# A change to a kernel

A Trainium2 kernel in Tile. Each change is traced through the code before it is run; then its result is given, and at the end why.

## The inputs

From the reference program:

~~~python
D_MODEL = 1024
BATCH = 1
SEQ = 512
DEPTH = 2
N_MIXERS = 3
POOL_WINDOWS = (2, 4, 8, 16)
POOL_GROUPS = len(POOL_WINDOWS)
POOL_GROUP_DIM = D_MODEL // POOL_GROUPS
SGU_CHUNK = 128
SGU_WIDTH = D_MODEL
SGU_HEAD_DIM = 128
SGU_HEADS = SGU_WIDTH // SGU_HEAD_DIM
MLA_HEADS = 16
MLA_Q_LORA = 256
MLA_KV_LORA = 128
MLA_NOPE = 128
MLA_ROPE = 64
MLA_V = 128
ROPE_THETA = 10000.0
Q_BLOCK = 128
D_FF = 4 * D_MODEL
RMS_EPS = 1e-6
LN_EPS = 1e-5
MAX_POS_OFFSET = 4096
N_POOL_LAYERS = len(range(0, DEPTH, N_MIXERS))
N_SGU_LAYERS = len(range(1, DEPTH, N_MIXERS))
N_MLA_LAYERS = len(range(2, DEPTH, N_MIXERS))
kernel_name = 'hybrid_pool_sgu_mla_decoder'
~~~

The reference program's inputs, by name, type and shape:

~~~text
x: float32 [1, 512, 1024]
c: float32 [1, 1024]
positions: int32 [1, 512]
ada_w: float32 [2, 1024, 6144]
ada_b: float32 [2, 6144]
norm_mix_g: float32 [2, 1024]
norm_mlp_g: float32 [2, 1024]
pool_w: float32 [1, 4, 256, 256]
pool_scale: float32 [1, 1024]
sgu_w_in: float32 [1, 1024, 2048]
sgu_ln_g: float32 [1, 1024]
sgu_ln_b: float32 [1, 1024]
sgu_w_s: float32 [1, 8, 128, 128]
sgu_b_s: float32 [1, 8, 128]
sgu_w_out: float32 [1, 1024, 1024]
mla_w_dq_dkv: float32 [0, 1024, 448]
mla_q_norm_g: float32 [0, 256]
mla_kv_norm_g: float32 [0, 128]
mla_w_uq: float32 [0, 256, 3072]
mla_w_ukv: float32 [0, 128, 4096]
mla_w_o: float32 [0, 2048, 1024]
mlp_w1: float32 [2, 1024, 4096]
mlp_w2: float32 [2, 4096, 1024]
final_g: float32 [1024]
~~~

## The kernel

This version passes the check below. Parts that the changes do not touch are left out, as marked.

~~~python
from contextlib import ExitStack
import concourse.bass as bass
import concourse.tile as tile
from concourse import mybir
from concourse._compat import with_exitstack
F32 = mybir.dt.float32
F32R = mybir.dt.float32r
AF = mybir.ActivationFunctionType
ALU = mybir.AluOpType
PSUM = bass.MemoryType.PSUM
PE = mybir.EngineType.PE
P = 128
D = 1024
S = 512
KD = D // P
NT = S // P
HEADS = 8
RMS_EPS = 1e-6
# ... lines 19 to 28 stand in the diff
    return 24 * n + 2 * k
def c_sh(n, k):
    return 24 * n + 2 * k + 1
def c_g(n, k):
    return 24 * n + 16 + k
# ... lines 34 to 49 left out
def decoder_kernel(ctx: ExitStack, tc: tile.TileContext, xtok, vecs, rows, fgrow, ada0, adag, ada1, pool_w, w1s, w1f, w1b, w2, w_v, w_u, w_o, wsT, lnp, bs, out):
    nc = tc.nc
    V, A, G, T = nc.vector, nc.scalar, nc.gpsimd, nc.tensor
    ctx.enter_context(tc.manual_schedule(engines={PE}))
    big = ctx.enter_context(tc.tile_pool(name="big", bufs=1))
    w4 = ctx.enter_context(tc.tile_pool(name="w4", bufs=3))
    wts = ctx.enter_context(tc.tile_pool(name="wts", bufs=5))
    cp = ctx.enter_context(tc.tile_pool(name="cp", bufs=1))
    sm = ctx.enter_context(tc.tile_pool(name="sm", bufs=3))
    ps = ctx.enter_context(tc.tile_pool(name="ps", bufs=4, space=PSUM))
    xz = ctx.enter_context(tc.tile_pool(name="xz", bufs=4, space=PSUM))
    ALL = slice(None)
    tok = [slice(P * t, P * t + P) for t in range(NT)]
    def shift(pool, words):
        if words % LINE:
            pool.tile([P, words % LINE], F32, name="shift", tag=f"shift{len(shifts)}", bufs=1)
            shifts.append(words)
# ... lines 67 to 69 left out
    def bank(name, pool=None):
        pool = pool or ps
        return pool.tile([P, S], F32, name=name, tag="mm" if pool is ps else "xz")
# ... lines 73 to 77 left out
    G.memset(mhalf, -0.5)
    ident = cp.tile([P, P], F32, name="ident")
    G.memset(ident, 0.0)
    G.affine_select(out=ident, in_=ident, compare_op=ALU.not_equal, fill=1.0, base=0, pattern=[[-1, P]], channel_multiplier=1)
    mods = [cp.tile([P, 48], F32, name=f"mods{i}") for i in range(2)]
    scl = [[cp.tile([P, KD], F32, name=f"scl{i}{n}") for n in range(2)] for i in range(2)]
    late = []
    def slot(tag, shape, name, dt=F32):
        pool = big if tag in ("P0", "P1", "P2", "P3", "R0", "R1", "R2", "S6", "S7") else late[0]
        return pool.tile(shape, dt, name=name, tag=tag)
    def hparts(tags):
        return [slot(t, [P, 2, 2, S], "hb", F32R) for t in tags]
    h_ = hparts(["P0", "P1", "P2", "P3"])
    x_ = [slot(f"R{h}", [P, 2, D], f"x{h}") for h in range(2)]
# ... lines 92 to 99 stand in the diff
        return h_[k // 2][:, 0, k % 2, c], h_[k // 2][:, 1, k % 2, c]
    def H2(k, c):
        return h_[k // 2][:, 0, :, c], h_[k // 2][:, 1, :, c]
    shift(sm, 64)
    def mod(i, c):
        return mods[i][:, c : c + 1]
    def raw4(src, name="raw"):
        r = w4.tile([P, D], F32, name=name, tag="w4")
# ... lines 108 to 118 stand in the diff
            V.tensor_tensor(l[:, c], r[:, c], f32(h[:, c]), ALU.subtract)
        return h, l
    def cut(hl_, *ix):
        return hl_[0][ix], hl_[1][ix]
    def mm3(o, w, m, first, last, two={}, **kw):
        (wh, wl), (mh, ml) = w, m
        for q, (a, b) in enumerate(((wl, mh), (wh, ml), (wh, mh))):
            at = two.get(q)
            for c in (slice(0, at), slice(at, None)) if at else (ALL,):
                T.matmul(o[:, c], a, b[:, c], start=first and q == 0 and not c.start, stop=last and q == 2 and c.stop is None, **kw)
    def finish_mods(i, b, pm):
        V.tensor_tensor(mods[i][:, 2 * b : 2 * b + 2], pm, vec[:, V_ADAB + 48 * i + 2 * b : V_ADAB + 48 * i + 2 * b + 2], ALU.add)
        n, q = divmod(b, 12)
        if q < 8:
            g0 = (V_MIX, V_MLP)[n] + 8 * i + q
            V.scalar_tensor_tensor(scl[i][n][:, q : q + 1], mod(i, 2 * b), 1.0, vec[:, g0 : g0 + 1], ALU.add, ALU.mult)
    pmv = {}
# ... lines 136 to 145 stand in the diff
        return w4.tile([P, D], F32, name="ada", tag="w4")
    def ada_pair(i, b, src, tag):
        r = slot(tag, [P, 2, D], "ada")
        nc.sync.dma_start(r, src.rearrange("q p c -> p q c"))
        pm = sm.tile([P, 2], F32, name="pmv", tag="pmv")
        for j in range(2):
            V.scalar_tensor_tensor(r[:, j], r[:, j], 1.0, cb, ALU.mult, ALU.mult, accum_out=pm[:, j : j + 1])
        finish_mods(i, b, pm)
    dram = ctx.enter_context(tc.tile_pool(name="dram", bufs=1, space=bass.MemoryType.DRAM))
    def spread_cols(cols, name):
        po = bank("pb")[0:KD, 0:P]
        T.transpose(po, cols, ident)
        r = sm.tile([KD, P], F32, name="line", tag="line", bufs=1)
# ... lines 159 to 165 stand in the diff
        G.dma_start(xd[h], x_[h])
    def reload(h, tag):
        x_[h] = slot(tag, [P, 2, D], f"x{h}")
        nc.sync.dma_start(x_[h], xd[h])
    def power(v, n):
        r = sm.tile([P, n], F32, name="rr", tag=f"rr{n}")
        G.tensor_tensor(r, v, mhalf[:, 0:n], ALU.pow)
        return r
    def rsqrt(src, mul, eps, n):
        v = sm.tile([P, n], F32, name="rv", tag=f"rv{n}")
        V.tensor_scalar(v, src, mul, eps, ALU.mult, ALU.add)
        return power(v, n)
    with (
        tc.tile_pool(name="st", bufs=1) as st,
        tc.tile_pool(name="st2", bufs=2) as st2,
        tc.manual_schedule(engines={mybir.EngineType.DVE, mybir.EngineType.Activation, mybir.EngineType.SP}),
    ):
# ... lines 183 to 187 left out
        for g in range(4):
            G.memset(band[:, :, g], 1.0 / (2 << g))
        m = band.rearrange("p n g w -> p (n g) w")
        G.affine_select(out=m, in_=m, compare_op=ALU.is_ge, fill=0.0, base=0, pattern=[[0, 8], [1, W]], channel_multiplier=-1)
        for g in range(4):
            m = band[:, :, g]
            G.affine_select(out=m, in_=m, compare_op=ALU.is_ge, fill=0.0, base=(2 << g) - 1, pattern=[[0, 2], [-1, W]], channel_multiplier=1)
# ... lines 195 to 197 left out
        def edges():
            for g in range(4):
                win = 2 << g
                m = band[:, 0, g, : win - 1]
                V.scalar_tensor_tensor(m, edge[:, : win - 1], float(win), m, ALU.mult, ALU.mult)
            m = band.rearrange("p n g w -> p (n g) w")[:, :, 0:P]
            V.tensor_tensor(m, m, ident.unsqueeze(1).to_broadcast([P, 8, P]), ALU.subtract)
        ss = cp.tile([P, NT], F32, name="ss")
        sqs = {e: st.tile([P, D], F32, name=f"sq{j}") for j, e in enumerate((V, A))}
        def squares(out, t, c, on):
            j = sqs[on][:, 0 : c.stop - c.start]
            if on is A:
                A.activation(j, X(t)[:, c], AF.Square, scale=D**-0.5, accum_out=out)
            else:
                V.scalar_tensor_tensor(j, X(t)[:, c], 1.0 / D, X(t)[:, c], ALU.mult, ALU.mult, accum_out=out)
        ca = st.tile([P, KD], F32, name="ca")
        A.activation(ca, vec[:, V_C : V_C + KD], AF.Silu)
        cab = st.tile([P, KD, P], F32, name="cab")
        psb = st.tile([P, D], F32, name="psb")
        def busy(name, o, what=None):
            what = cab.rearrange("p k c -> p (k c)") if what is None else what
            n = min(256, what.shape[-1])
            for _ in range(BUSY.get(name, 0)):
                T.matmul(o[:, 0:n], ones, what[:, 0:n], start=True, stop=True)
        def spread_row(o, r, f):
            for n in range(2):
# ... lines 224 to 226 left out
                T.matmul(pc, ones[32 * r : 32 * r + 1, :], row[32 * r : 32 * r + 1, S * n : S * n + S], start=True, stop=True)
                A.activation(o[:, S * n : S * n + S], pc, f)
        bandr = st.tile([P, NT, 4, W], F32, name="bandr")
        rt = []
        def rms():
            v0 = sm.tile([P, NT], F32, name="rv4", tag="rv4")
            V.tensor_scalar(v0, ss, RMS_EPS, None, ALU.add)
            rt.append(power(v0, NT))
        def bands():
            for t in range(NT):
                A.activation(bandr[:, t], band[:, 1 if t else 0], AF.Copy, scale=rt[0][:, t : t + 1])
        slots = [(w4, "w4")] * 3 + [(wts, "wh"), (wts, "wl")] * 5
        tiles, taken, nslot = {}, {tag: [] for tag in ("w4", "wh", "wl")}, [0]
        queue = LOADS.split()
        pw = st.tile([P, KD, 256], F32, name="pw")
        def places(name):
            kind = name.rstrip("0123456789")
            if kind == "n" and int(name[1]) > 1:
                return slots[0:1]
            return [slots[(nslot[0] + j) % len(slots)] for j in range({"ag": 2, "m": 1, "gt": 1, "n": 1}.get(kind, 0))]
# ... lines 247 to 253 stand in the diff
                taken[tag].append(False)
                nslot[0] += kind != "n" or d[0] <= 1
            if kind == "x":
                for t in range(NT):
                    nc.sync.dma_start(X(t), xtok[t])
            elif kind == "pw":
                c = slice(2 * d[0], 2 * d[0] + 2)
                nc.sync.dma_start(pw[:, c], pool_w[:, c])
            elif kind == "raw":
                sweep_load(d[0])
        def loads():
            def free(pool, tag):
                bufs = 3 if pool is w4 else 5
                return len(taken[tag]) < bufs or taken[tag][-bufs]
            while queue and all(free(*at) for at in places(queue[0])):
                load(queue.pop(0))
        def take(name, j=0):
            r, tag, n = tiles.pop((name, j))
            taken[tag][n] = True
            return r
        def column(name, out):
            r = take(name)
            V.scalar_tensor_tensor(r, r, 1.0, cb, ALU.mult, ALU.mult, accum_out=out)
        b0 = st.tile([P, KD], F32, name="b0")
        pm4 = [sm.tile([P, 4], F32, name="pm4", tag=f"pm4{g}", bufs=1) for g in range(4)]
        pmg = [sm.tile([P, 2], F32, name="pmg", tag=f"pmg{g}", bufs=1) for g in range(4)]
        def m(g, j):
            column(f"m{g}{j}", pm4[g][:, j : j + 1])
        def fin(g):
            win = 2 << g
            c, k = slice(4 * g, 4 * g + 4), slice(2 * g, 2 * g + 2)
            V.tensor_tensor(mods[0][:, c], pm4[g], vec[:, V_ADAB + c.start : V_ADAB + c.stop], ALU.add)
            V.scalar_tensor_tensor(scl[0][0][:, k], mods[0][:, c.start : c.stop : 2], 1.0, vec[:, V_MIX + k.start : V_MIX + k.stop], ALU.add, ALU.mult)
            sh = mods[0][:, c.start + 1 : c.stop : 2]
            V.scalar_tensor_tensor(b0[:, k], sh, win * (1.0 / win), sh, ALU.mult, ALU.subtract)
# ... lines 289 to 339 left out
        def sums_of(g, t, on=A):
            squares(ssg[:, t, g : g + 1], t, slice(256 * g, 256 * g + 256), on)
        pxs = {}
        def turn(g):
# ... lines 344 to 365 left out
            r = st2.tile([P, D], F32, name="raw", tag="raw")
# ... lines 367 to 401 left out
        work = dict(
# ... lines 403 to 405 left out
            sq=lambda t, on=A: squares(ss[:, t : t + 1], t, slice(0, D), on),
            sm=sums_of, rms=rms, edge=edges, bandr=bands, m=m, n=n_, nf=n_fin, fin=fin, gm=gm, gt=gt, gc=gc, bc=bc, we=we,
            win=windows, pd=pooled, pr=product, ad=add, tn=turn, td=turned, s=lambda _: sum3(), tot=tot,
# ... lines 409 to 411 left out
        for op in WORK.split():
            on_v, op = op.endswith("V"), op.rstrip("V")
            kind, d = op.rstrip("0123456789"), [int(c) for c in op if c.isdigit()]
            work[kind](*d, *([V] if on_v else []))
# ... lines 416 to 418 left out
        for k in range(KD):
            norm_hi(k)
            if k + 1 < KD:
                queue += [n for n in (f"n{k + 1}0", f"raw{k + 1}", f"n{k + 1}1") if n not in LOADS]
# ... lines 423 to 434 left out
            if k == KD - 2:
                spill(0)
                spill(1)
            (xh, xl), (wh, wl) = H(k, ALL), wk[k][1:]
            fs = [slice(P * f, P * f + P) for f in range(SWEEP)]
            for f in range(EARLY):
                T.matmul(sweep[f], wl[:, fs[f]], xh, start=(k == 0), stop=False)
                T.matmul(sweep[f], wh[:, fs[f]], xh, start=False, stop=False)
            for f in range(EARLY):
                T.matmul(sweep[f], wh[:, fs[f]], xl, start=False, stop=(k == KD - 1))
# ... lines 445 to 452 stand in the diff
    first, half = slice(0, 256), slice(256, 512)
    def minus(o, p, q):
        V.tensor_tensor(o, p, q, ALU.subtract)
    def parts(o, a):
        A.activation(o[0], a, AF.Copy)
        V.tensor_tensor(o[1], a, f32(o[0]), ALU.subtract)
    class Sums:
        def __init__(self):
            self.of = {1: lambda k: H(k, first), 2: lambda k: H(4 + k, first), 4: lambda k: H(4 + k, half), 7: lambda k: H(k, half)}
        def step(self, n):
            def a(r, j):
                return h32[j][:, :, 256 * r : 256 * r + 256]
            def operand(m, tag):
                t = slot(tag, [P, 2, 4, 256], "as", F32R)
                self.of[m] = lambda k: (t[:, 0, k], t[:, 1, k])
                return t[:, 0], t[:, 1]
            if n == 0:
                minus(a(1, 0), a(1, 0), a(1, 1))
                parts(operand(5, "R2"), a(1, 0))
            elif n == 1:
                minus(a(1, 0), a(1, 0), a(0, 0))
                parts(operand(6, "R0"), a(1, 0))
            elif n == 2:
                V.tensor_tensor(a(0, 1), a(0, 1), a(1, 0), ALU.add)
                V.scalar_tensor_tensor(a(1, 0), a(1, 0), -1.0, a(1, 1), ALU.mult, ALU.subtract)
                parts(operand(3, "R1"), a(0, 1))
# ... lines 479 to 489 stand in the diff
            if at not in gs:
                gs[at] = slot(GS[4 * at[0] + 2 * r + j], [P, 2, 4, 256], "g")
            return gs[at][:, c % 2]
        def y(t, dh):
            if t // 2 not in ys:
                ys[t // 2] = slot(YS[t // 2], [P, 2, D], "y")
            return ys[t // 2][:, t % 2, S * dh : S * dh + S]
        def square(t):
            A.activation(t, t, AF.Square)
        def put(f, po):
            c, q = divmod(f, 8)
            j, p = divmod(q, 4)
            with tc.high_priority():
                for r in range(2):
                    A.activation(G_(c, r, j)[:, p], po[:, 256 * r : 256 * r + 256], AF.Relu)
        def squares(f):
            c, q = divmod(f, 8)
            j, p = divmod(q, 4)
            for r in range(2):
                square(G_(c, r, j)[:, p])
        def f_prep(u):
            return split(raw4(w1f[u - SWEEP]))
        def f_run(u, w):
            po = bank("po")
            wv = w[0].rearrange("p (k c) -> p k c", k=KD), w[1].rearrange("p (k c) -> p k c", k=KD)
            for k in range(KD):
                mm3(po, cut(wv, ALL, k), H(k, ALL), k == 0, k == KD - 1)
            put(u, po)
            squares(u)
        blks = {}
        def chain(c):
# ... lines 521 to 531 stand in the diff
                return blk(c, j, r, n)
            def add(o, r, n):
                G.dma_start(o, w1b[i, 2 * c + j, r, n], accum_op=ALU.add)
            t = b(0, 0)
            if m in (5, 6):
                V.tensor_tensor(t, t, b(*CHAIN[m]), ALU.add)
# ... lines 538 to 548 stand in the diff
            c, j, m = u
            banks = XS if m in IN_X else ZS
            start, stop = m in (1, 5, 2), m in (4, 3, 2)
            if start:
                banks[c, j] = bank(f"b{c}{j}{m}q", xz if m in IN_X else ps)
            po = banks[c, j].rearrange("p (a t) -> p a t", a=2)
            wv = w[0].rearrange("p (k c) -> p k c", k=4), w[1].rearrange("p (k c) -> p k c", k=4)
            for f in range(2):
                for k in range(4):
                    mm3(po[:, f], cut(wv, ALL, k, slice(P * f, P * f + P)), asums.of[m](k), start and f + k == 0, stop and f + k == 4, skip_group_check=True)
            r, n = TAKES[m]
            t = G_(c, r, j)[:, 2 * n : 2 * n + 2]
            with tc.high_priority():
                if m in (1, 6, 5):
                    A.activation(t, po, AF.Copy)
                elif m == 2:
                    V.tensor_tensor(t, t, po, ALU.add)
                elif m == 3:
                    V.tensor_tensor(t, po, t, ALU.subtract)
                elif m == 7:
                    V.tensor_tensor(t, t, po, ALU.subtract)
                else:
                    A.activation(t, po, AF.Relu)
            if m in (2, 3, 7):
                A.activation(t, t, AF.Relu)
            if m in (2, 3, 7, 4):
# ... lines 575 to 581 stand in the diff
                ts[c] = [slot(f"{TS[c]}{q}", [P, D], "bt") for q in range(2)]
            for q in range(2):
                nc.sync.dma_start(ts[c][q], piece(c, 0, 0, q))
        def piece(c, r, n, q):
            return w2[i, c, r, n][:, 2 * q : 2 * q + 2].rearrange("p a b -> p (a b)")
        def b_load(c):
            t = slot(XT[c % 2], [P, 2, D], "b")
# ... lines 589 to 594 stand in the diff
                return G_(c, r, j)
            a = {1: q(0, 0), 5: q(1, 0), 6: q(1, 0), 3: q(0, 0), 7: q(1, 0), 2: q(0, 1), 4: q(1, 1)}[m]
            if m == 5:
                minus(a, a, q(1, 1))
            elif m == 6:
                minus(a, a, q(0, 0))
            elif m == 3:
# ... lines 602 to 608 stand in the diff
            if m == 3 and c not in b2:
                b_load(c)
            nxt = {1: CHAIN[5], 5: CHAIN[6], 6: CHAIN[4], 3: (0, 1)}.get(m)
            w = []
            for q in range(2):
                r = raw4(piece(c, 1, 0, q)) if m == 2 else (b2 if m in (3, 7) else ts)[c][q]
                w.append(split(r))
                if nxt:
                    G.dma_start(r, piece(c, *nxt, q), accum_op=ALU.add)
# ... lines 618 to 640 stand in the diff
                    final(3, 0, 0, S, banks[1], None)
                else:
                    for n in range(2):
                        cs = slice(256 * n, 256 * n + 256)
                        for p in range(4):
                            wv = cut(w[p // 2], ALL, slice(S * (p % 2) + cs.start, S * (p % 2) + cs.stop))
                            mm3(banks[1][:, cs], cut(o, ALL, p, 1), wv, False, p == 3, skip_group_check=True)
                        final(3, 0, cs.start, 256, banks[1][:, cs], None)
                return
            if c < 3:
                return
            r, dh = TAKES[m]
            for hf in range(2):
                t = 2 * r + hf
                yt = y(t, dh)
# ... lines 656 to 683 stand in the diff
                continue
            if kind == "x":
                u()
                continue
            x = real.index(n)
# ... lines 689 to 710 stand in the diff
        s, cs = sums[t]
        A.activation(tmp, xt, AF.Square, scale=D**-0.5, accum_out=s[:, len(cs) : len(cs) + 1])
        cs.append(c0)
        if len(cs) == 2:
            V.tensor_scalar(s[:, 3:4], s[:, 0:1], s[:, 1:2], RMS_EPS, ALU.add, ALU.add)
        elif len(cs) == 3:
            V.tensor_tensor(s[:, 3:4], s[:, 3:4], s[:, 2:3], ALU.add)
    def rms(t):
        return power(sums.pop(t)[0][:, 3:4], 1)
    def normed(hf, i, n):
        xs = []
        x2 = slot(f"R{hf}", [P, 2, D], "xs") if n else None
        for r in range(2):
            t = x2[:, r] if n else w4.tile([P, D], F32, name="xs", tag="w4")
            A.activation(t, X(2 * hf + r), AF.Copy, scale=rms(2 * hf + r))
            xs.append(t)
        c = slice(256 * hf, 256 * hf + 256)
        if (i, n, hf) == (1, 0, 0):
            h_[:] = hparts(["S0", "S1", "S2", "S3"])
        if (i, n, hf) == (1, 1, 0):
            h32[:] = [slot(f"P{j}", [P, 4, S], "h32") for j in range(2)]
            h_[:] = hparts(["S0", "S1", "S2", "S3"])
        for k in range(0, KD, 2):
            px = bank("px")
# ... lines 735 to 780 stand in the diff
    v2 = [slot(f"P{r}", [P, 2, D], "v") for r in range(2)]
    vt = [v2[t // 2][:, t % 2].rearrange("p (a b) -> p a b", a=2) for t in range(NT)]
    lnt = [slot(f"T0{n}", [P, D], "lnt") for n in range(2)]
    wb = [slot(f"T1{n}", [P, HEADS, P], "wsbs") for n in range(2)]
    for n in range(2):
        nc.sync.dma_start(lnt[n], lnp[D * n : D * n + D].rearrange("(o a) -> o a", o=1).to_broadcast([P, D]))
    nc.sync.dma_start(wb[0], wsT)
    nc.sync.dma_start(wb[1], bs.rearrange("(o a b) -> o a b", o=1, a=HEADS).to_broadcast([P, HEADS, P]))
    G.affine_select(
        out=wb[0], in_=wb[0], compare_op=ALU.is_ge, fill=0.0, base=0, pattern=[[0, HEADS], [1, P]], channel_multiplier=-1
    )
    for ch in range(2):
        wv = blocks(w_v[ch])
        for hf in range(2):
            ts = (2 * hf, 2 * hf + 1)
            pos = {t: bank("po", xz) for t in ts}
            for k in range(KD):
# ... lines 798 to 804 stand in the diff
        v = vt[t]
        stt = sm.tile([P, 2, V.BN_STATS_DIM], F32, name="stt", tag="stt")
        for ch in range(2):
            V.bn_stats(stt[:, ch, :], v[:, ch])
        ag = sm.tile([P, V.BN_AGGR_DIM], F32, name="ag", tag="ag")
        V.bn_aggr(ag, stt)
        r = rsqrt(ag[:, 1:2], 1.0, LN_EPS, 1)
        V.tensor_scalar(v, v, ag[:, 0:1], r, ALU.subtract, ALU.mult)
        for n, op in ((0, ALU.mult), (1, ALU.add)):
            V.tensor_tensor(v, v, lnt[n].rearrange("p (a b) -> p a b", a=2), op)
    u, gt, wu = {}, {}, {}
    u4 = [slot(f"T2{n}", [P, 2, S], "u") for n in range(2)] + [slot("R0", [P, 4, S], "u")]
    ur, gt2 = {}, {}
    ex = [lambda: spread_cols(mods[1][:, c_g(0, 0) : c_g(0, 0) + KD], "gainm")]
    ex += [lambda q=q: ada_tile(1, q, ada1[8 + q], get4) for q in range(24, 40)]
    ex[0:0] = [lambda q=q: ada_tile(1, q, ada1[8 + q], get4) for q in range(16, 24)]
    def do_u(n):
        for q in range(n, min(n + 3, KD)):
            if q not in wu:
                if q % 2 == 0:
                    ur[q // 2] = slot(("R1", "R2")[q // 2 % 2], [P, 2, D], "ur")
                    nc.sync.dma_start(ur[q // 2], w_u[q : q + 2].rearrange("q p c -> p q c"))
                wu[q] = split(ur[q // 2][:, q % 2])
        po = bank("po")
        wv = wu[n][0].rearrange("p (k c) -> p k c", k=KD), wu[n][1].rearrange("p (k c) -> p k c", k=KD)
        for k in range(KD):
            mm3(po, cut(wv, ALL, k), H(k, ALL), k == 0, k == KD - 1)
        u[n] = u4[n // 2][:, n % 2] if n < 4 else u4[2][:, n - 4]
        A.activation(u[n], po, AF.Gelu)
        for _ in range(3):
            if ex:
                ex.pop(0)()
    def do_mix(hd):
        po = bank("po", xz)
        ch, c0 = hd // 4, P * (hd % 4)
        for t in range(NT):
            T.matmul(po[:, tok[t]], vt[t][:, ch, c0 : c0 + P], wb[0][:, hd], start=True, stop=True)
        p4 = po.rearrange("p (a b) -> p a b", a=4)
        V.tensor_tensor(p4, p4, wb[1][:, hd, :].unsqueeze(1).to_broadcast([P, 4, P]), ALU.add)
# ... lines 844 to 852 left out
    for dh in range(2):
# ... lines 854 to 856 left out
        for t, ks in ((0, range(early)), (1, range(early)), (0, range(early, KD)), (1, range(early, KD)), (2, range(KD)), (3, range(KD))):
            if t not in pos:
                pos[t] = bank("po", xz)
            for k in ks:
                mm3(pos[t], cut(gt[k], ALL, tok[t]), wo(k), k == 0, k == KD - 1)
            if KD - 1 in ks:
                gated(t, S * dh, S, pos[t])
                if ex:
                    ex.pop(0)()
                if dh == 1 and t == 2:
                    normed(0, 1, 1)
                    spill(0)
    fgb = []
    def load_fg():
        fgb.append(big.tile([P, D], F32, name="fgb", tag="cb"))
        nc.sync.dma_start(fgb[0], fgrow.rearrange("(o a) -> o a", o=1).to_broadcast([P, D]))
    def out_rows(t):
        r = rms(t)
        for j in range(2):
            c = slice(S * j, S * j + S)
            V.scalar_tensor_tensor(X(t)[:, c], X(t)[:, c], r, fgb[0][:, c], ALU.mult, ALU.mult)
            nc.sync.dma_start(out[t, :, j], X(t)[:, c])
    done = []
    def last1(t, dh, c0, n, src, y):
        gated(t, S * dh + c0, n, src, y)
        done.append(t)
# ... lines 883 to 887 left out
        if done.count(t) == 1:
            V.tensor_tensor(xt[:, S:D], xt[:, S:D], fgb[0][:, S:D], ALU.mult)
        elif done.count(t) == 2:
            V.tensor_tensor(xt[:, 0:256], xt[:, 0:256], fgb[0][:, 0:256], ALU.mult)
        else:
            r = rms(t)
            A.activation(xt[:, S:D], xt[:, S:D], AF.Copy, scale=r)
            nc.scalar.dma_start(out[t, :, 1], xt[:, S:D])
# ... lines 896 to 920 stand in the diff
        sh, sc, g = (8 * (3 * n + m) for m in range(3))
        for k in range(KD):
            tiles += [sc + k, sh + k]
        tiles += [g + k for k in range(KD)]
    return tiles
def _lay_out(inp):
    import numpy as np
    def f(name):
        return np.asarray(inp[name], dtype=np.float32)
    def cols(v):
        return v.reshape(-1, P).T
    def fmajor(w, ct):
        return w.reshape(KD, P, -1, ct).transpose(2, 1, 0, 3).reshape(-1, P, KD * ct)
    def halves(w):
        return w.reshape(4, 2, P, 2, S).transpose(3, 0, 2, 1, 4)
# ... lines 936 to 939 left out
    d["vecs"] = np.concatenate([cols(v) for v in (f("c"), adab, f("norm_mix_g"), f("norm_mlp_g"))], axis=1)
# ... lines 941 to 946 left out
    d["ada1"] = np.concatenate([v0[40:48], aw[1].transpose(1, 2, 0)])
    d["pool_w"] = f("pool_w")[0].reshape(8, P, 256).transpose(1, 0, 2)
    w1 = f("mlp_w1")
    d["w1s"] = w1[0].reshape(KD, P, -1)[:, :, 0 : P * SWEEP]
    d["w1f"] = fmajor(w1[0][:, P * SWEEP : D], P)
    d["w1b"] = w1.reshape(2, 2, 4, P, 8, 2, 256).transpose(0, 4, 1, 5, 3, 2, 6).reshape(2, 8, 2, 2, P, D)
    w2 = f("mlp_w2").reshape(2, 4, 2, 4, P, 2, S)
# ... lines 954 to 962 left out
def kernel(**inputs):
# ... lines 964 to 967 left out
    for name, a in _lay_out(inputs).items():
        arrays[f"in_{name}"] = a
        args.append(nc.dram_tensor(f"in_{name}", a.shape, mybir.dt.from_np(a.dtype), kind="ExternalInput").ap())
    args.append(nc.dram_tensor("out_0", (4, P, 2, S), F32, kind="ExternalOutput").ap())
# ... lines 972 to 976 left out
~~~

## The check

Each version is built for the chip and then run in the instruction-level simulator with its race detector on. The run must end, and the outputs must be finite and agree with the reference within bounds. A version can fail by a data race, a semaphore race, a deadlock, NaN or inf, wrong values, a read of memory that it has not written, or a refusal by the build. The simulator fills memory that was never written with NaN and refuses most reads of bytes that still belong to an earlier tile. Tile gives a tile its slot at its first write; tiles of one tag take their slots in the order in which the code first writes them, while other ready work may be reordered; a deadlock over slots is found when the kernel is built.

## Change 1, to the kernel above

~~~diff
--- before.py
+++ after.py
@@ -19,10 +19,10 @@
 LN_EPS = 1e-5
 SWEEP = 7
 LATE = 5
-PAD = 112
-BLK = 3
-EX = 6
-EXW, EXE = 8, 2.2
+UNDER = 16
+LEAD = 4
+EX = 12
+EXW, EXE, EXP, LAG, AHEAD = 3, 1.8, 61, 3, 5
 LINE = 128
 V_C, V_ADAB, V_MIX, V_MLP, V_N = 0, 8, 104, 120, 136
 def c_sc(n, k):
@@ -92,8 +92,7 @@
     slot("R2", [P, 8, 256], "pad")
     h32 = [slot(f"S{6 + j}", [P, 4, S], "h32") for j in range(2)]
     cb = big.tile([P, D], F32, name="cb", tag="cb")
-    gb = big.tile([P, D], F32, name="gb", tag="gb")
-    shift(big, 16)
+    gbs = [big.tile([P, D], F32, name="gb", tag="gb")]
     def X(t):
         return x_[t // 2][:, t % 2]
     def H(k, c):
@@ -108,11 +107,11 @@
         nc.sync.dma_start(r, src)
         return r
     def wtile(tag, dt=F32R):
-        return wts.tile([P, D], dt, name=tag, tag=tag)
-    def wpair():
-        return wtile("wh"), wtile("wl")
-    def split(r, n=1):
-        h, l = wpair()
+        return wts.tile([P, D + 64], dt, name=tag, tag=tag)
+    def wpair(at=0):
+        return tuple(wtile(tag)[:, at : at + D] for tag in ("wh", "wl"))
+    def split(r, n=1, at=0):
+        h, l = wpair(at)
         for q in range(n):
             c = slice(D // n * q, D // n * (q + 1))
             A.activation(h[:, c], r[:, c], AF.Copy)
@@ -136,10 +135,12 @@
     def ada_tile(i, t, src, get):
         r = get()
         nc.sync.dma_start(r, src)
+        ada_column(i, t, r)
+    def ada_column(i, t, r, keep=lambda ins: ins):
         b, j = divmod(t, 2)
         if j == 0:
             pmv[i, b] = sm.tile([P, 2], F32, name="pmv", tag="pmv")
-        V.scalar_tensor_tensor(r, r, 1.0, cb, ALU.mult, ALU.mult, accum_out=pmv[i, b][:, j : j + 1])
+        keep(V.scalar_tensor_tensor(r, r, 1.0, cb, ALU.mult, ALU.mult, accum_out=pmv[i, b][:, j : j + 1]))
         if j == 1:
             finish_mods(i, b, pmv.pop((i, b)))
     def get4():
@@ -159,7 +160,8 @@
         A.activation(r, po, AF.Copy)
         line = dram.tile([KD, P], F32, name=name)
         G.dma_start(line, r)
-        G.dma_start(gb, line.rearrange("(o k) p -> o (k p)", o=1).to_broadcast([P, D]))
+        gbs[:] = [big.tile([P, D], F32, name="gb", tag="gb")]
+        G.dma_start(gbs[0], line.rearrange("(o k) p -> o (k p)", o=1).to_broadcast([P, D]))
     xd = {}
     def spill(h):
         xd[h] = dram.tile([P, 2, D], F32, name=f"xd{h}")
@@ -247,7 +249,7 @@
         def load(name):
             kind, d = name.rstrip("0123456789"), [int(c) for c in name if c.isdigit()]
             for j, (pool, tag) in enumerate(places(name)):
-                r = pool.tile([P, D], F32, name="ada", tag=tag) if pool is w4 else wtile(tag, F32)
+                r = pool.tile([P, D], F32, name="ada", tag=tag) if pool is w4 else wtile(tag, F32)[:, 0:D]
                 src = {"ag": lambda g: adag[GM.index(g), j], "m": lambda g, q: ada0[4 * g + q], "gt": lambda g, q: ada0[32 + 2 * GT.index(g) + q], "n": lambda k, q: ada0[16 + 2 * k + q]}[kind]
                 nc.sync.dma_start(r, src(*d))
                 tiles[name, j] = r, tag, len(taken[tag])
@@ -445,8 +447,7 @@
             for f in range(EARLY, SWEEP):
                 mm3(sweep[f], ((wh[:, fs[f]], wl[:, fs[f]])), (xh, xl), k == 0, k == KD - 1)
     late.append(ctx.enter_context(tc.tile_pool(name="late", bufs=1)))
-    shift(late[0], PAD)
-    ORDER = (1, 5, 6, 3, 7, 2, 4)
+    ORDER = (1, 5, 6, 3, 2, 7)
     IN_X = (1, 6, 7, 4)
     CHAIN = {5: (0, 1), 6: (1, 1), 4: (1, 0)}
     TAKES = {1: (0, 0), 2: (0, 0), 6: (0, 1), 3: (0, 1), 5: (1, 1), 7: (1, 1), 4: (1, 0)}
@@ -479,11 +480,11 @@
             else:
                 for k in (0, 2):
                     parts(H2(k, half), a(1, 0)[:, k : k + 2])
-    def mlp(i, extra, wait, every, units, final):
+    def mlp(i, extra, units, final):
         GS = ["S0", "S1", "S4", "S5", "S2", "S3", "S6", "S7"] if i == 0 else ["S4", "S5", "S6", "S7", "P2", "P0", "P3", "P1"]
         YS = ["P0", "P1"] if i == 0 else ["S0", "S1"]
         XT = ["P2", "P3"] if i == 0 else ["S2", "S3"]
-        TS = ["T0", "T2", "T1", "R2"]
+        TS = ["T0", "T2", "R2", "T1"]
         gs, ys, asums = {}, {}, Sums()
         def G_(c, r, j):
             at = c // 2, r, j
@@ -521,11 +522,20 @@
             for q in range(2):
                 t = blks[c, q, 0, 0] = slot(f"T{c % 2}{q}", [P, D], f"ch{c}{q}q")
                 nc.sync.dma_start(t, w1b[i, 2 * c + q, 0, 0])
+        spare = []
+        def in_gb(c, j, r, n):
+            return ((r, n) == (1, 0) and (i, c, j) != (1, 0, 0)) or (i, r, n, j) == (1, 1, 1, 1) and c < 2
         def blk(c, j, r, n):
             if (c, j, r, n) not in blks:
-                blks[c, j, r, n] = raw4(w1b[i, 2 * c + j, r, n], f"raw{c}{j}{r}{n}q")
+                if in_gb(c, j, r, n):
+                    assert spare.pop(0) == (c, j, r, n)
+                    t = blks[c, j, r, n] = gbs.pop() if gbs and i == 0 else big.tile([P, D], F32, name=f"raw{c}{j}{r}{n}q", tag="gb")
+                    nc.sync.dma_start(t, w1b[i, 2 * c + j, r, n])
+                else:
+                    blks[c, j, r, n] = raw4(w1b[i, 2 * c + j, r, n], f"raw{c}{j}{r}{n}q")
             return blks[c, j, r, n]
         more = {}
+        ss_ = [u for k, u in units if k == "s"]
         def s_prep(u):
             c, j, m = u
             def b(r, n):
@@ -538,11 +548,13 @@
             if m == 5:
                 add(b(0, 1), 1, 1)
             wb = b(1, 1) if m == 3 else b(1, 0) if m == 2 else b(0, 1) if m == 7 else t
-            w = split(wb)
+            w = split(wb, 1, UNDER)
             if m == 6:
                 add(t, *CHAIN[4])
             for at in more.get(u, ()):
                 blk(*at)
+            if spare and (u == ss_[0] or in_gb(c, j, *{2: (1, 0), 3: (1, 1)}.get(m, (0, 0)))):
+                blk(*spare[0])
             return w
         XS, ZS = {}, {}
         def s_run(u, w):
@@ -575,7 +587,7 @@
                 square(t)
         ts, b2 = {}, {}
         def t_load(c):
-            if c == 3:
+            if c == 2:
                 t = slot("R2", [P, 2, D], "bt")
                 ts[c] = [t[:, q] for q in range(2)]
             else:
@@ -589,6 +601,7 @@
             b2[c] = [t[:, q] for q in range(2)]
             for q in range(2):
                 nc.sync.dma_start(b2[c][q], piece(c, 1, 1, q))
+        turn = []
         def p_prep(u):
             c, m = u
             def q(r, j):
@@ -602,7 +615,8 @@
                 V.tensor_tensor(a, q(0, 1), q(1, 0), ALU.add)
             elif m == 7:
                 V.scalar_tensor_tensor(a, a, -1.0, q(1, 1), ALU.mult, ALU.subtract)
-            o = slot(f"R{c % 2}", [P, 2, 4, 2, P], "o", F32R)
+            turn.append(u)
+            o = slot(f"R{len(turn) % 2}", [P, 2, 4, 2, P], "o", F32R)
             parts((o[:, 0].rearrange("p a h t -> p a (h t)"), o[:, 1].rearrange("p a h t -> p a (h t)")), a)
             if m == 1 and c not in ts:
                 t_load(c)
@@ -618,23 +632,29 @@
             if m == 7 and c + 2 < 4:
                 b_load(c + 2)
             return (o[:, 0], o[:, 1]), w
-        XB, ZB = {}, {}
+        XB, ZB, WB = {}, {}, {}
         def p_run(u, ready):
             c, m = u
             o, w = ready
-            banks = XB if m in IN_X else ZB
+            banks = XB if m in IN_X else WB if m == 2 else ZB
             start, stop = c == 0 and m in (1, 5, 2), c == 3 and m in (4, 3, 2)
             if start:
                 for hf in range(2):
                     banks[hf] = bank("pm", ps if m == 2 else xz)
             end = m == 4 and c == 3
-            for n in range(8):
-                p, hf = (n % 4, n // 4) if end else (n // 2, n % 2)
+            if not end:
+                for q in range(2):
+                    for n, (a, b) in enumerate(((0, 0), (1, 0), (0, 1))):
+                        for p in range(2):
+                            for hf in range(2):
+                                T.matmul(banks[hf], o[a][:, 2 * q + p, hf], w[q][b][:, S * p : S * p + S], start=start and q + n + p == 0, stop=stop and q + n + p == 4, skip_group_check=True)
+            for n in range(8) if end else ():
+                p, hf = n % 4, n // 4
                 wv = cut(w[p // 2], ALL, slice(S * (p % 2), S * (p % 2) + S))
-                if (end and i and hf):
+                if i and hf:
                     continue
-                mm3(banks[hf], cut(o, ALL, p, hf), wv, start and p == 0, stop and p == 3, skip_group_check=True)
-                if end and p == 3 and hf == 0:
+                mm3(banks[hf], cut(o, ALL, p, hf), wv, False, p == 3, skip_group_check=True)
+                if p == 3 and hf == 0:
                     final(2, 0, 0, S, banks[0], None)
             if end:
                 if i == 0:
@@ -656,28 +676,25 @@
                 if m in (1, 5, 6):
                     with tc.high_priority():
                         A.activation(yt, banks[hf], AF.Copy, scale=-1.0 if m == 6 else 1.0)
-                elif m in (3, 7):
+                else:
                     with tc.high_priority():
                         V.tensor_tensor(yt, yt, banks[hf], ALU.subtract if m == 7 else ALU.add)
-                else:
-                    final(t, dh, 0, S, banks[hf], yt)
         def sum_up(t, dh):
             final(t, dh, 0, S, y(t, dh), None)
         run_ = {"f": f_run, "s": s_run, "p": p_run}
         prep = {"f": f_prep, "s": s_prep, "p": p_prep}
         calls = dict(sum=sum_up, tl=t_load, bl=b_load, cl=chain, a=asums.step, put=put, sq=squares, xl=lambda h: reload(h, XT[h]))
         items = {"f": 1, "s": 1, "p": 2}
-        ss_ = [u for k, u in units if k == "s"]
         need = {}
         for n, (c, j, m) in enumerate(ss_):
             for at in {2: [(c, j, 1, 0)], 5: [(c, j, 0, 1)], 6: [(c, j, 1, 1)]}.get(m, []):
                 need.setdefault(at, n)
+        spare[:] = [at for at in need if in_gb(*at)]
         for at, n in need.items():
-            if n >= BLK:
-                more.setdefault(ss_[n - BLK], []).append(at)
+            if not in_gb(*at):
+                more.setdefault(ss_[max(n - LEAD, 0)], []).append(at)
         real = [n for n, (k, u) in enumerate(units) if k in prep]
         ready = {}
-        extra, n_s, total = list(extra), 0, len(extra)
         for n, (kind, u) in enumerate(units):
             if kind in calls:
                 calls[kind](*u)
@@ -689,22 +706,20 @@
             s = 0
             for m in real[x:]:
                 s += items[units[m][0]]
-                if s > 5 and m != n:
+                if s > AHEAD and m != n:
                     break
                 if m not in ready:
                     ready[m] = prep[units[m][0]](units[m][1])
-            if kind == "s":
-                n_s += 1
-                while extra and n_s >= wait + every * (total - len(extra)):
-                    extra.pop(0)()
+            for f in extra.get(x, ()):
+                f()
             run_[kind](u, ready[n])
     sums = {}
     def gated(t, c0, n, src, y=None):
-        tmp = sm.tile([P, S], F32, name="tmp", tag="tmp")[:, 0:n]
+        tmp = sm.tile([P, S], F32, name="tmp", tag="tmp", bufs=2)[:, 0:n]
         xt = X(t)[:, c0 : c0 + n]
         if y is not None:
             V.tensor_tensor(y, y, src, ALU.add)
-        V.tensor_tensor(tmp, src if y is None else y, gb[:, c0 : c0 + n], ALU.mult)
+        V.tensor_tensor(tmp, src if y is None else y, gbs[0][:, c0 : c0 + n], ALU.mult)
         V.tensor_tensor(xt, xt, tmp, ALU.add)
         if t not in sums:
             sums[t] = sm.tile([P, 4], F32, name="sums", tag=f"sums{t}", bufs=1), []
@@ -735,46 +750,64 @@
             for q in range(2):
                 for r in range(2):
                     T.transpose(px[:, 256 * q + P * r : 256 * q + P * r + P], xs[r][:, P * (k + q) : P * (k + q) + P], ident)
-            tt = h32[k // 4][:, k % 4 : k % 4 + 2, c] if i and n else sm.tile([P, 2, 256], F32, name="tt", tag="tmp")
+            tt = h32[k // 4][:, k % 4 : k % 4 + 2, c] if i and n else sm.tile([P, 2, 256], F32, name="tt", tag="tmp", bufs=2)
             for q in range(2):
                 a, b = scl[i][n][:, k + q : k + q + 1], mod(i, c_sh(n, k + q))
-                if q:
-                    A.activation(tt[:, q], px[:, 256:512], AF.Identity, bias=b, scale=a)
+                if q or n:
+                    A.activation(tt[:, q], px[:, 256 * q : 256 * q + 256], AF.Identity, bias=b, scale=a)
                 else:
                     V.tensor_scalar(tt[:, q], px[:, 0:256], a, b, ALU.mult, ALU.add)
             if (i, n, hf) != (1, 1, 1):
                 parts(H2(k, c), tt)
     def s_units(c, j, ms=ORDER):
         return [("s", (c, j, m)) for m in ms]
-    def p_units():
+    def rest(*at):
+        us = s_units(*at, ORDER[1:])
+        for g in range(2 * at[0] + at[1] + 1, 8):
+            at, last = divmod(g, 2), at
+            us += s_units(*at, (1,)) + s_units(*last, (4,)) + s_units(*at, ORDER[1:] if g < 7 else (5, 6, 3, 7, 2))
+        return us + s_units(*at, (4,))
+    def p_units(*sums):
         us = [("p", (c, m)) for m in (1, 5, 6) for c in range(4)]
-        us += [("p", u) for u in ((0, 3), (1, 3), (0, 7), (1, 7), (2, 3), (3, 3), (2, 7), (3, 7))]
-        after(us, ("p", (1, 5)), ("bl", (0,)), ("bl", (1,)))
-        us += [("p", (0, 2)), ("xl", (0,)), ("xl", (1,)), ("p", (1, 2)), ("sum", (0, 1)), ("sum", (1, 1)), ("p", (2, 2)), ("p", (3, 2))]
-        us += [("p", (0, 4)), ("sum", (2, 1)), ("sum", (3, 1)), ("p", (1, 4)), ("p", (2, 4)), ("p", (3, 4))]
+        us += [("p", u) for u in ((0, 3), (1, 3), (1, 2), (0, 7), (1, 7), (2, 3), (3, 3), (2, 2), (2, 7), (3, 7), (3, 2))]
+        us.insert(4, ("p", (0, 2)))
+        after(us, ("p", (1, 6)), ("bl", (0,)), ("bl", (1,)))
+        us += [("p", (c, 4)) for c in range(4)]
+        after(us, ("p", (2, 2)), ("xl", (0,)))
+        after(us, ("p", (2, 7)), ("xl", (1,)))
+        after(us, ("p", (3, 7)), ("sum", (0, 1)), ("sum", (1, 1)))
+        for at, t, dh in sums:
+            after(us, ("p", at), ("sum", (t, dh)))
         return us
-    def spread(i, name):
-        return lambda: spread_cols(mods[i][:, c_g(1, 0) : c_g(1, 0) + KD], name)
     def after(us, at, *what):
         n = us.index(at) + 1
         us[n:n] = what
-    def ada_slot(t):
-        return lambda: slot(f"T2{t % 2}", [P, D], "ada")
-    ex = [lambda q=q: ada_tile(0, 40 + q, ada1[q], ada_slot(q)) for q in range(8)]
-    ex += [lambda q=q: ada_tile(1, q, ada1[8 + q], ada_slot(q)) for q in range(EX)]
+    def spread(i, name):
+        return lambda: spread_cols(mods[i][:, c_g(1, 0) : c_g(1, 0) + KD], name)
+    def columns(cols, when):
+        extra = {}
+        for n, (i, t, src, tag) in enumerate(cols):
+            r = []
+            def fetch(src=src, tag=tag, r=r):
+                r.append(slot(tag, [P, D], "ada") if tag else get4())
+                tc.keep_in_program_order(nc.sync.dma_start(r[0], src))
+            def column(i=i, t=t, r=r):
+                ada_column(i, t, r[0], tc.keep_in_program_order)
+            extra.setdefault(int(when(n)), []).append(fetch)
+            extra.setdefault(int(when(n)) + (LAG if tag else 2), []).insert(0, column)
+        return extra
+    cols = [(0, 40 + q, ada1[q]) for q in range(8)] + [(1, q, ada1[8 + q]) for q in range(16)]
+    cols = [(*c, f"T2{n % 2}" if n < 8 + EX else None) for n, c in enumerate(cols)]
+    ex = columns(cols, lambda n: EXW + EXE * n if n < 8 + EX else EXP + n - 8 - EX)
     us = [("cl", (1,)), ("cl", (2,))] + [("put", (f, sweep[f])) for f in (3, 0, 1, 2, 4, 5, 6)] + [("f", 7), ("a", (0,))]
     us += s_units(1, 0, (1, 2)) + [("a", (1,)), ("sq", (0,)), ("sq", (1,))] + s_units(1, 1, (1, 2)) + [("a", (2,)), ("sq", (2,)), ("sq", (3,))] + s_units(1, 0, (5, 6)) + [("a", (3,)), ("sq", (4,)), ("sq", (5,)), ("sq", (6,))]
     us += s_units(1, 0, (3, 7)) + s_units(1, 1, (5,)) + s_units(1, 0, (4,)) + s_units(1, 1, (6, 3, 7)) + s_units(2, 0, (1,)) + s_units(1, 1, (4,)) + [("cl", (3,))]
-    us += s_units(2, 0, ORDER[1:]) + s_units(2, 1) + s_units(3, 0) + s_units(3, 1)
-    after(us, ("s", (2, 1, 2)), ("x", spread(0, "gain0")))
+    us += rest(2, 0)
     after(us, ("s", (3, 1, 3)), ("tl", (0,)))
-    us += p_units()
+    us += p_units(((3, 2), 0, 0), ((3, 2), 1, 0), ((1, 4), 2, 1), ((1, 4), 3, 1))
     after(us, ("p", (1, 4)), ("x", lambda: normed(0, 1, 0)))
-    at = us.index(("p", (1, 5)))
-    for q in range(EX, 16):
-        us.insert(at + 1, ("x", lambda q=q: ada_tile(1, q, ada1[8 + q], get4)))
-        at += 2
-    mlp(0, ex, EXW, EXE, us, lambda t, dh, c0, n, src, y: gated(t, S * dh + c0, n, src, y))
+    after(us, ("p", (1, 5)), ("x", spread(0, "gain0")))
+    mlp(0, ex, us, lambda t, dh, c0, n, src, y: gated(t, S * dh + c0, n, src, y))
     def blocks(src):
         w = [split(raw4(src[q].rearrange("p a b -> p (a b)"))) for q in range(4)]
         return lambda k: cut(w[k // 2], ALL, slice(S * (k % 2), S * (k % 2) + S))
@@ -798,7 +831,8 @@
                 for t in ts:
                     mm3(pos[t], H(k, tok[t]), wv(k), k == 0, k == KD - 1)
                 if k == LATE and (ch, hf) == (0, 0):
-                    normed(1, 1, 0)
+                    with tc.high_priority():
+                        normed(1, 1, 0)
             for t in ts:
                 A.activation(vt[t][:, ch], pos[t], AF.Gelu)
     for t in range(NT):
@@ -896,25 +930,27 @@
             V.scalar_tensor_tensor(xt[:, 256:S], xt[:, 256:S], r, fgb[0][:, 256:S], ALU.mult, ALU.mult)
             V.tensor_scalar(xt[:, 0:256], xt[:, 0:256], r, None, ALU.mult)
             nc.sync.dma_start(out[t, :, 0], xt[:, 0:S])
-    ex = [lambda q=q: ada_tile(1, 40 + q, ada1[48 + q], ada_slot(q)) for q in range(8)]
+    ex = columns([(1, 40 + q, ada1[48 + q], f"T2{q % 2}") for q in range(8)], lambda n: 20 + 2 * n)
     def h_late():
         for k in (4, 6):
             parts(H2(k, slice(256, 512)), h32[1][:, k - 4 : k - 2, 256:512])
     def second():
-        normed(1, 1, 1)
+        with tc.high_priority():
+            normed(1, 1, 1)
         spill(1)
     us = [("cl", (0,)), ("cl", (1,))] + s_units(0, 0, (1, 2)) + s_units(0, 1, (1,)) + [("x", second), ("a", (0,))] + s_units(0, 1, (2,)) + [("a", (1,)), ("x", h_late)] + s_units(1, 0, (1, 2)) + [("a", (2,))] + s_units(1, 1, (1, 2)) + [("a", (3,))]
-    for n, (c, j) in enumerate(((0, 0), (0, 1), (1, 0), (1, 1), (2, 0))):
-        us += s_units(c, j, (5,) if c < 2 else (1,))
-        if n:
-            us += s_units((n - 1) // 2, (n - 1) % 2, (4,)) + ([("cl", (c + 1,))] if n in (2, 4) else [])
-        us += s_units(c, j, (6, 3, 7) if c < 2 else ORDER[1:])
-    us += s_units(2, 1) + s_units(3, 0) + s_units(3, 1)
-    after(us, ("s", (2, 1, 2)), ("x", spread(1, "gain1")))
+    for m in (5, 6, 3, 7):
+        us += [("s", (0, j, m)) for j in range(2)]
+    us += [("s", (1, 0, 5)), ("s", (0, 0, 4)), ("s", (1, 1, 5)), ("s", (0, 1, 4)), ("cl", (2,))]
+    for m in (6, 3, 7):
+        us += [("s", (1, j, m)) for j in range(2)]
+    us += [("s", (2, 0, 1)), ("s", (1, 0, 4))] + rest(2, 0)
+    after(us, ("s", (2, 0, 5)), ("s", (1, 1, 4)), ("cl", (3,)))
     after(us, ("s", (2, 1, 4)), ("x", load_fg))
     after(us, ("s", (3, 1, 3)), ("tl", (0,)))
-    us += p_units()
-    mlp(1, ex, 24, 2, us, last1)
+    us += p_units(((0, 4), 0, 0), ((0, 4), 1, 0), ((1, 4), 2, 1), ((2, 4), 3, 1))
+    after(us, ("p", (1, 5)), ("x", spread(1, "gain1")))
+    mlp(1, ex, us, last1)
 def _ada_columns():
     tiles = []
     for n in range(2):
~~~

### Trace

1. Hunks in order.
- Constants: `PAD`, `BLK` go; `UNDER`, `LEAD`, `EXP`, `LAG`, `AHEAD` come.
- `gb` becomes the list `gbs` (pool `big`, tag "gb", one slot); the `shift` pads of `big` and `late` go.
- `wts` tiles grow to D+64 columns, and `split` takes an offset.
- `ada_tile` is divided; `spread_cols` makes a fresh gb tile.
- `load` slices its tile.
- `ORDER` loses 4 and moves 2; `TS` swaps R2 and T1.
- `blk` puts some blocks in tag "gb"; `s_prep` prefetches them.
- `p_prep` alternates R0/R1 by `turn`; `p_run` gets `WB` and a new matmul loop, and m=2 adds into y.
- `extra` becomes a dict keyed by unit index; `tmp` goes to two buffers.
- `normed` affine moves to ACT for n=1; unit lists are rebuilt (`rest`, `p_units`, `columns`), and two `normed` calls get high priority.

2. Space. The ten wts slots grow by 64·4 = 256 B each: +2560. Removed: 112·4 = 448 and 16·4 = 64 from the shifts, and one `tmp` of 512·4 = 2048. The printed net is 0 B, so no growth. The slice 16:1040 fits in 1088 columns, and 64 bytes is a multiple of the element size, as the Trainium skill's SBUF page asks of an operand's start.

3. Does `rest(2, 0)` cover every product once? It gives (2,0) 5,6,3,2,7. Then g=5: (2,1,1), (2,0,4), (2,1) 5,6,3,2,7; g=6 the same for (3,0) with (2,1,4); g=7: (3,1,1), (3,0,4), (3,1) 5,6,3,7,2. Last is (3,1,4). The right side `divmod(g, 2), at` is evaluated before assignment, so `last` is the old pair. The callers supply (2,0,1). Complete.

4. Is m=2 after 3 legal in `s_run`? ZS opens at 5 and stops at 3; m=2 opens its own bank and stops in it. It adds into (0,0), filled by m=1; 3 consumes (0,1), filled by 6. Independent. In layer 1 four XS banks are open at once, equal to `xz` bufs=4; (2,0,1) comes after (0,0,4) and (0,1,4), so a bank is free.

5. Does `assert spare.pop(0) == ...` hold?
- Layer 0: `spare` holds the (c,j,1,0) blocks in the order of the m=2 units. The first is fetched at ss_[0], each later one after the previous m=2 split.
- Layer 1: the order is (0,1,1,0), (1,0,1,0), (1,1,1,0), (0,1,1,1), (1,1,1,1), (2,0,1,0), and on. Triggers: ss_[0]; (0,1,2); (1,0,2); (1,1,2); (0,1,3); (1,1,3); (2,0,2). Unit (0,0,2) triggers nothing, since `(i, c, j) != (1, 0, 0)` excludes it; (0,0,3) fails the j=1 test.
- Block (0,1,1,1) is read by m=6 and last by m=3, whose split precedes the next fetch.
One slot is enough and the assert holds.

6. Can a gated product read weights left in gb? In layer 0 `gbs.pop()` removes the tile from the list, and the block's DMA writes it. The next gated comes after `spread(0, "gain0")` at p(1,5), which stores a new tile in `gbs`. In layer 1 `gbs[0]` stays the stale gain tile until spread gain1, also at p(1,5). The first `sum` is after p(3,7). All gb blocks are split during the s units, before that.

7. w4, three slots, with LEAD 4. Layer 1: index 4 takes (0,0,0,1), 5 takes (0,1,0,1), 6 takes (0,0,1,1). At 12 the split of (0,0,3) frees one before `more` takes (1,0,0,1); at 14 (0,0,7) frees one for (1,1,0,1); at 15 (0,1,7) frees one for 16. Layer 0 at index 6: (1,0,3) is split first, then (1,1,1,1) is taken. Never four live.

8. Ada columns. x = int(3+1.8n): 3,4,6,8,10,12,13,15,… to 37, all distinct, so `insert(0, column)` cannot reverse a pair. Fetch n+2 comes 3 or 4 units after fetch n and shares the T2 slot; the column at +3 is put in front of a fetch at the same x. The last four use w4 at x=61..64, with columns at 63..66. Layer 0 has 43 units before p, so p(1,4) is 68, and `normed(0,1,0)` there reads finished mods. The gain columns end near x=18, before p(1,5) at 49.
In layer 1 columns end at 37, and `load_fg`, which replaces `cb`, follows (2,1,4) at 42. T2 is next taken by `t_load(1)`, prepped at 42 at the earliest in layer 0, after the last T2 column at 40.

9. R slots. In layer 0 p(0,1) is prepped at x=40 (1+1+1+2=5 items) and writes R1. Operand 3 lives in R1 and its last unit (3,1,3) is x=39. p(1,1) at x=42 writes R0, whose operand 6 ended at x=38. R2 for c=2 follows (3,1,5). Later preps reach one unit ahead, so the o tile two turns old has been multiplied already.

10. The new `p_run` loop. Start is at q=n=p=0, for each hf in its own bank; stop is at 1+2+1=4, the last. Pairs (0,0),(1,0),(0,1) are hi·hi, lo·hi, hi·lo, the same three products as `mm3`. One start per bank, so the zero-region rule of the Trainium skill's PSUM page is kept.
WB holds two `ps` banks from p(0,2) to p(3,2); ZB and XB hold the four `xz`. spread's "pb" needs one more `ps` bank; two are left.

11. Is the early m=2 operand right? It reads q(0,1), which no other m alters: 5, 6 and 7 write q(1,0), and 3 writes q(0,0). Its result lands in y(·,0) through the `else` branch with add, after m=1 at c=3 copied there. Sum (0,0) and (1,0) follow p(3,2) or p(0,4), so nothing is missed.

12. `xl(0)` after p(2,2) rewrites P2 (S2 in layer 1), held by b2[2] until p(2,7). That prep runs at x of p(2,2), whose look-ahead is 2+2=4, before `xl`. `xl(1)` after p(2,7) likewise follows the prep of p(3,7). Both precede the first gated.

13. High priority around `normed` changes ready order only; PE stays in program order, and the tags R1 and "mm" are written in code order. The ACT affine takes [P,1] bias and scale with a PSUM input, which ScalarE may read. `tc.keep_in_program_order` has no printed definition; each column it pins follows its own fetch, and each reused T2 slot's earlier column is printed first, so the pins close no cycle.

14. Left-out lines may still name `gb` or take "tmp" with other bufs; nothing printed does. The riskiest new access is block data in the single gb slot against gain reads, closed by `gbs[:] = [big.tile(...)]` at p(1,5) before any `sum`. No fault was found; the forecast is a pass.

Verdict before the run: it passes the check (chance of passing: 77 in 100).

### Result

The version passed the check. It also gave the right result on a Trainium2 chip.

## Why change 1 passed

A near version deadlocked:

~~~text
DeadlockException: Deadlock detected!
Tile raw1010q_928 (needed by I-929, InstDMACopy from kernel.py::532) is waiting for a slot of tag 'gb' of pool 'big' (bufs=1); all of that tag's slots are held by raw1110q_926.
Tile fgb_6246 (needed by I-6247, InstDMACopy from kernel.py::895) is waiting for a slot of tag 'cb' of pool 'big' (bufs=1); all of that tag's slots are held by cb_104.
Tile b_2878 (needed by I-2879, InstDMACopy from kernel.py::599) is waiting for a slot of tag 'P2' of pool 'big' (bufs=1); all of that tag's slots are held by hb_97.
[cut]
~~~

From that version to this one (the hunks that bear on the fault; 11 others are left out):

~~~diff
--- before.py
+++ after.py
@@ -20,9 +20,8 @@
 SWEEP = 7
 LATE = 5
-PAD = 112
 UNDER = 16
-LEAD = {(1, 0): 3, (0, 1): 3, (1, 1): 3}
+LEAD = 4
 EX = 12
-EXW, EXE, EXP, LAG, AHEAD = 4, 1.4, 61, 2, 5
+EXW, EXE, EXP, LAG, AHEAD = 3, 1.8, 61, 3, 5
 LINE = 128
 V_C, V_ADAB, V_MIX, V_MLP, V_N = 0, 8, 104, 120, 136
@@ -526,8 +523,12 @@
                 t = blks[c, q, 0, 0] = slot(f"T{c % 2}{q}", [P, D], f"ch{c}{q}q")
                 nc.sync.dma_start(t, w1b[i, 2 * c + q, 0, 0])
+        spare = []
+        def in_gb(c, j, r, n):
+            return ((r, n) == (1, 0) and (i, c, j) != (1, 0, 0)) or (i, r, n, j) == (1, 1, 1, 1) and c < 2
         def blk(c, j, r, n):
             if (c, j, r, n) not in blks:
-                if (r, n) == (1, 0) and (i, c, j) != (1, 0, 0):
-                    t = blks[c, j, r, n] = big.tile([P, D], F32, name=f"raw{c}{j}{r}{n}q", tag="gb")
+                if in_gb(c, j, r, n):
+                    assert spare.pop(0) == (c, j, r, n)
+                    t = blks[c, j, r, n] = gbs.pop() if gbs and i == 0 else big.tile([P, D], F32, name=f"raw{c}{j}{r}{n}q", tag="gb")
                     nc.sync.dma_start(t, w1b[i, 2 * c + j, r, n])
                 else:
@@ -552,4 +554,6 @@
             for at in more.get(u, ()):
                 blk(*at)
+            if spare and (u == ss_[0] or in_gb(c, j, *{2: (1, 0), 3: (1, 1)}.get(m, (0, 0)))):
+                blk(*spare[0])
             return w
         XS, ZS = {}, {}
@@ -682,12 +686,12 @@
         calls = dict(sum=sum_up, tl=t_load, bl=b_load, cl=chain, a=asums.step, put=put, sq=squares, xl=lambda h: reload(h, XT[h]))
         items = {"f": 1, "s": 1, "p": 2}
-        ss_ = [u for k, u in units if k == "s"]
         need = {}
         for n, (c, j, m) in enumerate(ss_):
             for at in {2: [(c, j, 1, 0)], 5: [(c, j, 0, 1)], 6: [(c, j, 1, 1)]}.get(m, []):
                 need.setdefault(at, n)
+        spare[:] = [at for at in need if in_gb(*at)]
         for at, n in need.items():
-            if n >= LEAD[at[2:]]:
-                more.setdefault(ss_[n - LEAD[at[2:]]], []).append(at)
+            if not in_gb(*at):
+                more.setdefault(ss_[max(n - LEAD, 0)], []).append(at)
         real = [n for n, (k, u) in enumerate(units) if k in prep]
         ready = {}
~~~

The easiest place to break is the one-slot tag "gb", which now serves w1 blocks as well as gains. The rule, as the check states it, is that tiles of one tag are first written in code order, so with one slot, and where the splits are themselves held in code order (here by the "wh"/"wl" slots), the first block fetched must be the first one consumed.

The near version broke this in layer 0. Its `if n >= LEAD[at[2:]]` with lead 3 skipped (1,0,1,0), needed at n=1. It attached (1,1,1,0), needed at n=3, to `ss_[0]`, so prep of (1,0,1) put raw1110q in the only slot. Prep of (1,0,2) then called `b(1,0)`, and raw1010q waited. The message names exactly that pair. The holder's split comes in prep of (1,1,2), after the split of raw1010q; likely the in-order "wh"/"wl" slots and the program-ordered PE closed the cycle. The waits on 'cb' and 'P2' are likely knock-on.

This version fills `spare` in need order, fetches `blk(*spare[0])` at `u == ss_[0]`, and fetches the next only after the split that reads the last one. `assert spare.pop(0) == (c, j, r, n)` refuses any other order, and `if not in_gb(*at)` keeps these blocks out of `more`.

The trace in hindsight. The forecast was right. Step 5 decided it: it traced `spare` for both layers and found each fetch placed after the split that frees the slot, which is what the near version lacked. Step 2's "no growth" is false for one phase: `late` opens only after `st` and `st2` have closed, so while those are open the 448 bytes of `PAD` are not there to be saved and the printed net is 2560 − 64 − 2048 = +448 bytes; the build that passed shows that this fits. The recount agrees: with `late` open, 2560 − 448 − 64 − 2048 = 0 bytes; p(1,4) at 43 + 25 = 68; the last layer 0 T2 column at 37 + 3 = 40; (2,1,4) at 42 in layer 1; one stop at 1 + 2 + 1 = 4.

Step 13 rested on the unprinted `tc.keep_in_program_order`, and step 14 left open other uses of "gb" and "tmp" in left-out lines. The pass settles both for this build, and the chip's right result supports it there.

To carry over. When prefetched blocks share a one-slot tag, list the fetches in code order against the order of use, including blocks whose need index is smaller than the lead; a skipped early block can let a later one take the slot.
